# A change to a kernel

A Trainium2 kernel in raw Bass. Each change is traced through the code before it is run; then its result is given, and at the end why.

## The inputs

From the reference program:

~~~python
D_MODEL = 1024
BATCH = 1
SEQ = 256
DEPTH = 2
CHUNK = 64
Q_BLOCK = 128
N_MIXERS = 2
ATTN_HEADS = 8
ATTN_HEAD_DIM = D_MODEL // (2 * ATTN_HEADS)
ALIBI_MAX_BIAS = 8.0
MLSTM_INNER = 2 * D_MODEL
MLSTM_HEADS = 4
MLSTM_HEAD_DIM = MLSTM_INNER // MLSTM_HEADS
MLSTM_CONV = 4
QKV_BLOCK = 4
FFN_DENSE = ((8 * D_MODEL // 3 + 127) // 128) * 128
N_EXPERTS = 8
TOP_K = 2
FFN_EXPERT = 7 * D_MODEL // 2
N_ATTN_LAYERS = (DEPTH + 1) // 2
N_MLSTM_LAYERS = DEPTH // 2
NORM_EPS = 1e-6
kernel_name = 'hybrid_diffattn_mlstm_moe_trunk'
_drawn_inputs = setup_inputs
def setup_inputs(seed: int = 0) -> dict:
    key = jax.random.key(seed)
    ks = jax.random.split(key, 32)
    f32 = jnp.float32
    D, NA, NM = D_MODEL, N_ATTN_LAYERS, N_MLSTM_LAYERS
    DI, NH, DA = MLSTM_INNER, MLSTM_HEADS, ATTN_HEAD_DIM
    G = DI // QKV_BLOCK
    def nrm(k, shape, scale):
        return jax.random.normal(k, shape, f32) * scale
    b_gate = jnp.concatenate([nrm(ks[19], (NM, NH), 0.1),
                              jnp.linspace(3.0, 6.0, NH, dtype=f32)[None, :] + nrm(ks[20], (NM, NH), 0.1)], axis=-1)
    return {
        'x': nrm(ks[0], (BATCH, SEQ, D), 1.0),
        'c': nrm(ks[1], (BATCH, D), 1.0),
        'mod_w': nrm(ks[2], (DEPTH, D, 6 * D), D ** -0.5),
        'mod_b': nrm(ks[3], (DEPTH, 6 * D), 0.02),
        'norm_g': 1.0 + nrm(ks[4], (DEPTH, 4, D), 0.05),
        'attn_w_in': nrm(ks[5], (NA, D, 3 * D), D ** -0.5),
        'attn_w_out': nrm(ks[6], (NA, D, D), D ** -0.5),
        'attn_lambda': nrm(ks[7], (NA, 4, DA), 0.1),
        'attn_subln': 1.0 + nrm(ks[8], (NA, 2 * DA), 0.05),
        'ffn_w_gate': nrm(ks[9], (NA, D, FFN_DENSE), D ** -0.5),
        'ffn_w_up': nrm(ks[10], (NA, D, FFN_DENSE), D ** -0.5),
        'ffn_w_down': nrm(ks[11], (NA, FFN_DENSE, D), FFN_DENSE ** -0.5),
        'mlstm_w_in': nrm(ks[12], (NM, D, 2 * DI), D ** -0.5),
        'mlstm_conv_w': nrm(ks[13], (NM, MLSTM_CONV, DI), MLSTM_CONV ** -0.5),
        'mlstm_conv_b': nrm(ks[14], (NM, DI), 0.02),
        'mlstm_w_q': nrm(ks[15], (NM, G, QKV_BLOCK, QKV_BLOCK), QKV_BLOCK ** -0.5),
        'mlstm_w_k': nrm(ks[16], (NM, G, QKV_BLOCK, QKV_BLOCK), QKV_BLOCK ** -0.5),
        'mlstm_w_v': nrm(ks[17], (NM, G, QKV_BLOCK, QKV_BLOCK), QKV_BLOCK ** -0.5),
        'mlstm_w_gate': nrm(ks[18], (NM, 3 * DI, 2 * NH), (3 * DI) ** -0.5),
        'mlstm_b_gate': b_gate,
        'mlstm_skip': 1.0 + nrm(ks[21], (NM, DI), 0.05),
        'mlstm_norm': 1.0 + nrm(ks[22], (NM, DI), 0.05),
        'mlstm_w_out': nrm(ks[23], (NM, DI, D), DI ** -0.5),
        'moe_w_router': nrm(ks[24], (NM, D, N_EXPERTS), D ** -0.5),
        'moe_b_router': nrm(ks[25], (NM, N_EXPERTS), 0.01),
        'moe_w_gate': nrm(ks[26], (NM, N_EXPERTS, D, FFN_EXPERT), D ** -0.5),
        'moe_w_up': nrm(ks[27], (NM, N_EXPERTS, D, FFN_EXPERT), D ** -0.5),
        'moe_w_down': nrm(ks[28], (NM, N_EXPERTS, FFN_EXPERT, D), FFN_EXPERT ** -0.5),
    }
def setup_inputs(seed=0):
    import zlib
    import numpy as np
    out = dict(_drawn_inputs(seed))
    spreads = {}
    factors = {}
    for name, (base, spread) in spreads.items():
        noise = np.random.default_rng([zlib.crc32(name.encode()), seed]).standard_normal(out[name].shape)
        drawn = base * np.exp(spread * noise) if base else spread * noise
        out[name] = __import__('jax').numpy.asarray(drawn.astype(out[name].dtype))
    for name, factor in factors.items():
        out[name] = (out[name] * factor).astype(out[name].dtype)
    return out
~~~

## The kernel

This version passes the check below. Parts that the changes do not touch are left out, as marked.

~~~python
from collections import namedtuple
from contextlib import ExitStack
import concourse.bass as bass
from concourse import mybir
ALU = mybir.AluOpType
ACT = mybir.ActivationFunctionType
F32 = mybir.dt.float32
I32 = mybir.dt.int32
U32 = mybir.dt.uint32
AX_X = mybir.AxisListType.X
P = 128
D = 1024
KT = D // P
S = 256
TT = S // P
# ... lines 16 to 33 left out
SLOTS = 7
SLOT = 4096
WC = 512
DK = SLOT // D
DOWN_CHUNKS = [2, 2, 2, 4, 4, 4, 4]
UB = 4
# ... lines 40 to 59 left out
EC = 3 * FE // WC
assert NPRE % SLOTS == 0 and EC % SLOTS == 0
PRE_USES = NPRE // SLOTS
FILLS = {}
FILLS["attn"] = 1 + KT // 2
FILLS["ffn"] = FILLS["attn"] + 12 + 2 * HEADS + 2 + KT // 2 + KT // 2
FILLS["x_m"] = FILLS["ffn"] + FT + 2 + KT // 2
FILLS["qkv"] = FILLS["x_m"] + 8
FILLS["cell"] = FILLS["qkv"] + 2 * IT
FILLS["moe"] = FILLS["cell"] + 6 * MH + 2 + KT // 2 + 2
def fills_after_z(h):
    return FILLS["cell"] + (6 * h - 2 if h else 0) + 3
EJ = FE // WC
FIRST = E - 1
RANKS = [0] + [(i + 1) // 2 if i % 2 else E - i // 2 for i in range(1, E)]
STEP = WC // P
WIDTHS = [P // 2] + list(range(P, S + 1, 16))
COARSE = [P // 2, P, P + P // 2, S]
HALF = P // 2
# ... lines 79 to 84 stand in the diff
    plans = []
    for places in GROUPS:
        units = []
        for r in range(EJ):
            for i in range(len(places)):
                wide = i == 0
                units.append(Unit(i, r, wide, fill, STEP if wide else 1, turn, down, STEP if wide else 1))
                fill += units[-1].fills
                down += units[-1].downs
                turn += 0 if wide else 1
# ... lines 95 to 106 left out
CAPS = [[min(S, (2 * S // RANKS[p] + 15) // 16 * 16) for p in places] for places in GROUPS]
ANY_BASE = [0, len(GROUPS[0])]
# ... lines 109 to 117 left out
def trunk(nc, a, out):
    with ExitStack() as ctx:
        def sb(name, shape, dt=F32):
            return ctx.enter_context(nc.sbuf_tensor(name, shape, dt))
        def sem(name):
            return ctx.enter_context(nc.semaphore(name))
# ... lines 124 to 134 left out
        slot_iota = sb("slot_iota", [P, S])
# ... lines 136 to 188 left out
        at = [0]
        def area(n, first=None):
# ... lines 191 to 239 left out
        picked = sb("picked", [P, 2, 4, 6])
        xq = area(KT * 448, 2048).rearrange("p (k s) -> p k s", k=KT)
        ehw = area(STEP * S).rearrange("p (k s) -> p k s", k=STEP)
        hn = area(2 * WC).rearrange("p (b n) -> p b n", b=2)
        ehn = area(2 * STEP * HALF).rearrange("p (b k s) -> p b k s", b=2, k=STEP)
        ytw = area(KT * S)
        yn = area(3 * WC).rearrange("p (i n) -> p i n", i=3)
        scat_w = area(TT * S).rearrange("p (t s) -> p t s", t=TT)
        scat_n = area(3 * S).rearrange("p (i s) -> p i s", i=3)
# ... lines 249 to 260 left out
        selw_n = ytw[:, TT * S:TT * S + TT * 3 * P].rearrange("p (t i s) -> p t i s", t=TT, i=3)
        sel_g = scratch[:, 0:TT * 448].rearrange("p (t s) -> p t s", t=TT)
        ps = ctx.enter_context(nc.psum_tensor("ps", [P, 8, 512], F32))
# ... lines 264 to 281 left out
        u_full = sem("u_full")
# ... lines 283 to 315 left out
        gates_full = sem("gates_full")
# ... lines 317 to 344 left out
        filled = sem("filled")
        silued = sem("silued")
        mulled = sem("mulled")
        turned = sem("turned")
        copied = sem("copied")
        down_full = sem("down_full")
        added = sem("added")
# ... lines 352 to 355 left out
        group_added = sem("group_added")
# ... lines 357 to 364 left out
        any_weighed = sem("any_weighed")
        any_turned = sem("any_turned")
        any_scattered = sem("any_scattered")
        any_y = sem("any_y")
# ... lines 369 to 374 stand in the diff
        def z_in(h):
            return xm[:, MK * h:MK * (h + 1), PAD:PAD + S]
        def head_weights(h):
            k = k_in[:, MK * h:MK * (h + 1), :].rearrange("p k s -> p (k s)")
            return k[:, 0:384], k[:, 384:768]
        def weights(matrix, first, n):
# ... lines 381 to 386 left out
            if matrix in ("attn_out", "down", "mlstm_out"):
                return w.rearrange("(k p) n -> p k n", p=P)[:, first:first + n, :]
            return w.rearrange("(k p) n -> p k n", p=P)[:, :, first:first + n]
        def slot_up(s, n=WC):
# ... lines 391 to 393 left out
        order = {(m, f): i for i, (m, f, n, r) in enumerate(PLAN)}
        read_by = []
        n_mod = n_down = n_y = 0
        for m, f, n, r in PLAN:
            j = f // WC
# ... lines 399 to 466 left out
        def pool_program(pool):
# ... lines 468 to 497 left out
            pool.affine_select(out=block4[:], in_=block4[:], compare_op=ALU.is_ge, fill=0.0, base=3,
                               pattern=[[4, P // 4]], channel_multiplier=-1)
            pool.iota(slot_iota[:], pattern=[[1, S]], base=0, channel_multiplier=0,
# ... lines 501 to 505 left out
            def power(src, dst, width):
                pool.wait_ge(var_ready, powers.next())
                pool.tensor_tensor(dst, src, exponent[:, 0:width], ALU.pow).then_inc(rstd_ready, 1)
# ... lines 509 to 516 left out
            power(var16, rstd16, TT * HEADS)
            output_and_input_powers()
            output_and_input_powers()
            pool.wait_ge(u_free, FILLS["x_m"])
            pool.memset(xm[:, :, 0:PAD], 0.0).then_inc(consts, 1)
# ... lines 522 to 528 stand in the diff
                    block4[:].unsqueeze(1).unsqueeze(3).broadcast_to([P, 3, P // 4, 4]),
                    ALU.mult).then_inc(bd_ready, 1)
            for h in range(MH):
                power(var, rstd, TT)
            output_and_input_powers()
            for t in range(TT):
                tile_power(t)
        def act_program(act):
# ... lines 537 to 540 left out
            act.dma_start(lam_in[:], a["attn_lambda"][0].unsqueeze(0).broadcast_to([P, 4, DA])).then_inc(lam_loaded, 16)
# ... lines 542 to 566 left out
            act.dma_start(b_gates[:], a["mlstm_b_gate"].broadcast_to([P, 2 * MH])).then_inc(small_loaded, 16)
            act.dma_start(b_router[:], a["moe_b_router"].broadcast_to([P, E])).then_inc(small_loaded, 16)
            act.wait_ge(consts, 1)
            act.wait_ge(u_free, 1)
            act.activation(cond[:, :, 31], c_cols, ACT.Silu).then_inc(cond_ready, 1)
# ... lines 572 to 613 left out
            for ft in range(FT):
                act.wait_ge(u_full, u + ft + 1)
                act.activation(hid[:, ft, :], ps[:, (u + ft) % UB, 0:S], ACT.Silu).then_inc(silu_ready, 1)
# ... lines 617 to 625 left out
            for h in range(MH):
# ... lines 627 to 632 left out
                act.activation(z_in(h), z_in(h), ACT.Silu).then_inc(silu_ready, 1)
# ... lines 634 to 640 left out
            def expert(e, width):
# ... lines 642 to 645 left out
                if tiles == 1:
                    for j in range(EJ + 1):
                        if j < EJ:
# ... lines 649 to 651 left out
                            act.activation(hx[0:width, j % 2, 0:WC], ps[0:width, 2 * (j % 2)], ACT.Silu).then_inc(silu_moe, STEP)
                        if j:
                            m = j - 1
                            act.wait_ge(turn_full, step_count(e, m))
                            act.activation(eh[:, STEP * m:STEP * j, 0:width],
                                           ps[:, 6 + m % 2].rearrange("p (c s) -> p c s", c=STEP)[:, :, 0:width],
                                           ACT.Copy).then_inc(turn_free, STEP)
                else:
                    for ft in range(ET):
                        act.wait_ge(step_full, ft_count(e, ft))
                        act.activation(eh[:, ft, 0:width], ps[:, ft % UB, 0:width], ACT.Silu).then_inc(silu_moe, 1)
                    act.nop().then_inc(turn_free, ET)
                act.wait_ge(freed, e * EC + (SLOTS + EC))
                for st in range(tiles):
                    for n in range(tiles):
                        r = second_half(sw[st]) if n else slice(0, sw[st])
# ... lines 668 to 676 stand in the diff
                            act.wait_ge(filled, u.fill + ft + 1)
                            if ft == 0 and u.round:
                                last = units[n // EJ * (u.round - 1)]
                                act.wait_ge(down_full, last.down + last.downs)
                            act.activation(ehw[:, ft], ps[:, (u.fill + ft) % UB, 0:S], ACT.Silu).then_inc(silued, 1)
                    else:
# ... lines 683 to 695 stand in the diff
                        hidden(units[s])
                    if s == 0:
                        act.wait_ge(group_turned, g + 1)
                        act.activation(scat_w, ps[:, 4].rearrange("p (t s) -> p t s", t=TT), ACT.Copy)
                        narrow = len(GROUPS[g]) - 1
                        act.activation(scat_n[:, 0:2], ps[:, 5].rearrange("p (i s) -> p i s", i=2), ACT.Copy)\
                            .then_inc(group_scat, 1 if narrow > 2 else 2)
                        if narrow > 2:
                            act.activation(scat_n[:, 2], ps[:, 6, 0:S], ACT.Copy).then_inc(group_scat, 1)
                    if s and not units[s - 1].wide:
                        turned_hidden(units[s - 1])
                for st in range(TT):
                    act.wait_ge(y_turned, 4 * g + 2 * st + 1)
                    act.activation(yw[:, st, 0:512], ps[:, 2 * st], ACT.Copy).then_inc(yw_act, 1)
            def any_group(g):
                units = UNITS[g]
                for s, u in enumerate(units):
                    v = ANY_UNIT[g] + s
                    for ft in range(STEP):
                        act.wait_ge(any_full, STEP * v + ft + 1)
                        if ft == 0 and s >= 2:
                            act.wait_ge(any_down, STEP * (v - 1))
                        act.activation(eha[v % 2][:, ft], ps[:, ft, 0:S], ACT.Silu).then_inc(any_silu, 1)
                for i, cap in enumerate(CAPS[g]):
# ... lines 720 to 725 left out
                    for st in range(tiles):
                        for half in range(2):
                            ins = act.activation(any_yw[0:sw[st], st, half * 512:(half + 1) * 512], ps[0:sw[st], 2 * st + half],
                                                 ACT.Copy)
                    ins.then_inc(any_copied, 1)
            def groups(wide):
                for g in range(2):
# ... lines 733 to 739 stand in the diff
            for t in range(TT):
                act.activation(xn[:, t], y_sum[:, t], ACT.Square, accum_out=sq_sum[:, t:t + 1]).then_inc(sq_ready, 1)
        def shape_of(width):
            return (width + P - 1) // P, [min(width - t, P) for t in range(0, width, P)]
        def second_half(sw):
            return slice(P // 2, P // 2 + sw) if sw <= P // 2 else slice(0, sw)
        def down_banks(g, s):
            return (0, 1, 2, 3) if UNITS[g][s + 1].turn % 2 else (0, 1, 3, 2)
        def ft_count(e, ft):
            return e * ET + (2 + ft + 1)
        def step_count(e, j):
            return ft_count(e, STEP * j + STEP - 1)
        def by_width(eng, e, body, widths):
            n = eng.value_load(counts[0:1, e:e + 1] if isinstance(e, int) else counts[0:1, bass.ds(e, 1)],
                               min_val=0, max_val=S)
            def choose(wider):
                if len(wider) == 1:
                    body(e, wider[0])
                    return
                half = len(wider) // 2
                with eng.If(n > wider[half - 1]):
                    choose(wider[half:])
                    eng.nop()
                with eng.Else():
                    choose(wider[:half])
                    eng.nop()
            with eng.If(n > widths[0]):
                choose(widths[1:])
                eng.nop()
            with eng.Else():
                body(e, widths[0])
                eng.nop()
        def pe_program(pe):
            u = Count()
            reads = Count()
            def bank():
                n = u.next()
                if n > UB:
                    pe.wait_ge(u_free, n - UB)
# ... lines 779 to 816 left out
            def transposes(src, ready, before):
                fills = [bank() for _ in range(KT // 2)]
                for t in range(TT):
                    pe.wait_ge(ready, before + t + 1)
                    for i, b in enumerate(fills):
# ... lines 822 to 824 left out
                        if t == TT - 1:
                            ins.then_inc(u_full, 1)
            def transposes_x(n):
                transposes(xn, xn_ready, TT * n)
            def broadcast_gate(diagonals):
                pe.wait_ge(diag_ready, diagonals)
                for i in range(2):
                    b = bank()
                    pe.matmul(b, ones[:], scratch[:, i * 512:(i + 1) * 512], start=True, stop=True).then_inc(u_full, 1)
            def project(matrix, chunks, lhs, free):
                pe.wait_ge(t_free, free)
                last = chunks[-1][0] + chunks[-1][1] - 1
                for first, n in chunks:
# ... lines 838 to 847 left out
                    if matrix == "mlstm_out":
                        ins.then_inc(freed, SLOTS - len(chunks) + 1 if first == 0 else 1)
# ... lines 850 to 860 left out
            ins.then_inc(u_full, 1)
# ... lines 862 to 871 left out
            for j in range(6):
                i = chunk("attn_in", j * WC)
                w = slot_up(i % SLOTS)
                for g in range(2):
# ... lines 876 to 882 left out
                    ins.then_inc(u_full, 1)
# ... lines 884 to 891 left out
            def scores(h):
                for c in range(2):
# ... lines 894 to 896 left out
                    pe.matmul(b[:, P:3 * P], qT[r, h, P:2 * P], kT[r, h, :], start=True, stop=True).then_inc(u_full, 1)
            def turn(h):
# ... lines 899 to 930 left out
            for j in range(6):
                n = min(WC, FF - j * WC)
                ig, iu = chunk("gate", j * WC), chunk("up", j * WC)
                wg, wu = slot_up(ig % SLOTS, n), slot_up(iu % SLOTS, n)
                for c in range(n // P):
# ... lines 936 to 938 left out
                    ins.then_inc(u_full, 1)
# ... lines 940 to 945 left out
            first = 0
# ... lines 947 to 953 left out
            def mlstm_in(j):
                i = chunk("mlstm_in", j * WC)
                w = slot_up(i % SLOTS)
                for g in range(2):
# ... lines 958 to 960 left out
                    ins.then_inc(u_full, 1)
            for j in range(4):
                mlstm_in(j)
            def gate_products(t):
                pe.wait_ge(u_free, FILLS["qkv"] + 2 * (t + 1))
# ... lines 966 to 971 left out
                ins.then_inc(gates_full, 1)
            for t in range(IT):
# ... lines 974 to 980 left out
                pe.matmul(b[:, S + P:2 * S], xt[:, P:S], blocks[:, 2], start=True, stop=True).then_inc(u_full, 1)
                b = bank()
                pe.matmul(b[:, 0:S], blocks[:, 0], xc[:, t], start=True, stop=True)
                pe.matmul(b[:, S:2 * S], blocks[:, 1], xc[:, t], start=True, stop=True).then_inc(u_full, 1)
# ... lines 985 to 990 left out
            ins.then_inc(gates_full, 1)
# ... lines 992 to 998 left out
            def m_scores(h):
# ... lines 1000 to 1006 left out
                ins.then_inc(u_full, 1)
            def m_values(h, scored):
# ... lines 1009 to 1013 left out
                ins.then_inc(u_full, 1)
# ... lines 1015 to 1019 left out
            def m_turn(h):
                pe.wait_ge(hh_ready, h + 1)
                for g in range(2):
# ... lines 1023 to 1027 left out
                    ins.then_inc(u_full, 1)
# ... lines 1029 to 1057 left out
            def expert(e, width):
                tiles, sw = shape_of(width)
                wide = max(width, P)
# ... lines 1061 to 1077 left out
                def step(j):
# ... lines 1079 to 1082 left out
                    wg, wu = slot_up((2 * j) % SLOTS), slot_up((2 * j + 1) % SLOTS)
# ... lines 1084 to 1091 left out
                    ins.then_inc(step_full, STEP)
                def turn(j, chunks_read):
# ... lines 1094 to 1100 left out
                    ins.then_inc(turn_full, STEP)
                def hidden_tile(ft):
# ... lines 1103 to 1106 left out
                    if ft >= UB:
                        pe.wait_ge(hx_ready, ft_count(e, ft - UB))
# ... lines 1109 to 1136 left out
                if tiles == 1:
                    for j in range(EJ):
                        step(j)
                        if j:
                            turn(j - 1, 4 if j == 1 else 2)
                    pe.wait_ge(scat_ready, e + 1)
                    down(0)
                    turn(EJ - 1, 0)
# ... lines 1145 to 1156 left out
                        for st in range(tiles):
                            ins = pe.matmul(ps[:, 4 + 2 * t + n], scat[0:sw[st], st, t * P:(t + 1) * P],
                                            ye[0:sw[st], st, n * 512:(n + 1) * 512], start=(st == 0), stop=(st == tiles - 1))
                ins.then_inc(spread, 1)
            pe.wait_ge(u_free, u.n)
# ... lines 1162 to 1170 stand in the diff
                owed = [0]
                def arrived(s, part):
                    c = GROUP_CHUNK[g][(s, part)]
                    pe.wait_ge(landed[c % SLOTS], 16 * (PRE_USES + c // SLOTS + 1))
                    return slot_up(c % SLOTS) if part < 2 else slot_down(c % SLOTS)
                def free_owed(ins):
                    if owed[0]:
                        ins.then_inc(freed, owed[0])
                        owed[0] = 0
                def gather():
                    pe.wait_ge(group_sel, g + 1)
                    for k in range(KT):
                        if k >= UB:
                            pe.wait_ge(group_x, KT * g + k - UB + 1)
                        for t in range(TT):
                            ins = pe.matmul(ps[:, k % UB, 0:base + w], xn[:, t, k * P:(k + 1) * P], sel_g[:, t, 0:base + w],
                                            start=(t == 0), stop=(t == TT - 1))
                        ins.then_inc(group_gathered, 1)
                def turn_selections():
                    pe.wait_ge(group_selw, g + 1)
                    if g:
                        pe.wait_ge(group_added, g)
                    else:
                        pe.wait_ge(y_added, 2)
                    for st in range(TT):
                        for t in range(TT):
                            ins = pe.transpose(ps[:, 4, st * S + t * P:st * S + (t + 1) * P],
                                               selw_w[:, t, st * P:(st + 1) * P], ident[:])
                            if st == t == 0:
                                free_owed(ins)
                    for i in range(narrow):
                        for t in range(TT):
                            ins = pe.transpose(ps[:, 5 + i // 2, (i % 2) * S + t * P:(i % 2) * S + (t + 1) * P],
                                               selw_n[:, t, i], ident[:])
                    ins.then_inc(group_turned, 1)
                def step(s):
                    u = units[s]
                    wg, wu = arrived(s, 0), arrived(s, 1)
                    if u.wide:
                        for ft in range(STEP):
                            if u.fill + ft >= UB:
                                pe.wait_ge(mulled, u.fill + ft - UB + 1)
                            for half, ws in enumerate((wg, wu)):
                                dst = ps[:, (u.fill + ft) % UB, half * S:half * S + w]
                                for k in range(KT):
                                    if s == ft == half == 0:
                                        pe.wait_ge(group_x, KT * g + max(k, u.fill % UB + UB) + 1)
                                    ins = pe.matmul(dst, ws[:, k, ft * P:(ft + 1) * P], xq[:, k, base:base + w],
                                                    start=(k == 0), stop=(k == KT - 1))
# ... lines 1220 to 1225 stand in the diff
                            pe.wait_ge(mulled, u.fill - UB + 1)
                        for k in range(KT):
                            x_k = xq[:, k, HALF * i:HALF * (i + 1)]
                            ins = pe.matmul(ps[0:HALF, u.fill % UB], x_k, wg[:, k, :], start=(k == 0), stop=(k == KT - 1))
                            if k == 0:
                                free_owed(ins)
                            ins = pe.matmul(ps[HALF:P, u.fill % UB], x_k, wu[:, k, :], start=(k == 0), stop=(k == KT - 1))
                        ins.then_inc(filled, 1)
                    owed[0] += 2
                def turn(s):
                    u = units[s]
                    pe.wait_ge(mulled, u.fill + 1)
                    if u.turn >= 2:
                        pe.wait_ge(copied, u.turn - 1)
# ... lines 1240 to 1246 stand in the diff
                            free_owed(ins)
                    ins.then_inc(turned, 1)
                def down(s):
                    u = units[s]
                    wd = arrived(s, 2)
                    if u.down:
                        pe.wait_ge(added, u.down)
                    if u.wide:
                        pe.wait_ge(mulled, u.fill + u.fills)
                        for b in down_banks(g, s):
                            if b >= 2:
                                pe.wait_ge(copied, units[s + 1].turn + (1 if b == down_banks(g, s)[-1] else 0))
                            for half in range(2):
                                dt = 2 * b + half
                                for k in range(STEP):
                                    ins = pe.matmul(ps[:, 4 + b, half * S:half * S + w], wd[:, k, dt * P:(dt + 1) * P],
                                                    ehw[:, k, 0:w], start=(k == 0), stop=(k == STEP - 1))
# ... lines 1264 to 1269 stand in the diff
                            for half in range(2):
                                ins = pe.matmul(ps[half * HALF:(half + 1) * HALF, 4 + u.turn % 2], ehn[:, u.turn % 2, k],
                                                wd[:, k, half * 512:(half + 1) * 512], start=(k == 0), stop=(k == STEP - 1))
                                if k == half == 0:
                                    free_owed(ins)
                        ins.then_inc(down_full, 1)
                    owed[0] += 1
                def turn_wide_output():
                    pe.wait_ge(mulled, units[-1].fill + units[-1].fills)
                    last = units[n - 1 - narrow]
                    pe.wait_ge(added, last.down + last.downs)
                    for st in range(tiles):
                        for dt in range(KT):
                            b = 2 * st + dt // 4
                            ins = pe.transpose(ps[:, b, (dt % 4) * P:(dt % 4 + 1) * P],
                                               ytw[:, dt * S + st * P:dt * S + (st + 1) * P], ident[:])
                            if st == dt == 0:
                                free_owed(ins)
                            if dt % 4 == 3:
# ... lines 1289 to 1300 stand in the diff
                        for half in range(2):
                            for st in range(tiles):
                                ins = pe.matmul(ps[:, 4 + 2 * t + half], scat_w[:, st, t * P:(t + 1) * P],
                                                yw[:, st, half * 512:(half + 1) * 512], start=False, stop=(st == tiles - 1))
                    ins.then_inc(group_spread, 1)
                gather()
                for s in range(n + 2):
# ... lines 1308 to 1311 left out
                    if 1 <= s <= n and not units[s - 1].wide:
                        turn(s - 1)
# ... lines 1314 to 1317 left out
            def any_group(g):
# ... lines 1319 to 1327 left out
                def free_owed(ins):
                    if owed[0]:
                        ins.then_inc(freed, owed[0])
                        owed[0] = 0
                def gather(i):
                    m = ANY_BASE[g] + i
                    pe.wait_ge(any_sel, m + 1)
                    for k in range(KT):
                        if KT * m + k >= UB:
                            pe.wait_ge(any_x, KT * m + k - UB + 1)
# ... lines 1338 to 1341 left out
                def step(s):
# ... lines 1343 to 1347 left out
                    for ft in range(STEP):
                        if s:
                            pe.wait_ge(any_hidden, STEP * (base + s - 1) + ft + 1)
# ... lines 1351 to 1358 left out
                def down(s):
                    w = CAPS[g][units[s].member]
                    wd = arrived(s, 2)
                    pe.wait_ge(any_hidden, STEP * (base + s + 1))
                    for b in range(UB):
                        if s:
                            pe.wait_ge(any_added, UB * (base + s - 1) + b + 1)
# ... lines 1366 to 1374 left out
                def spread_member(i):
# ... lines 1376 to 1387 left out
                    for st in range(tiles):
                        for dt in range(KT):
                            first = offset[i] + st * P
                            ins = pe.transpose(ps[0:sw[st], 2 * st + dt // 4, (dt % 4) * P:(dt % 4 + 1) * P],
                                               ya[:, dt, first:first + sw[st]], ident[:])
# ... lines 1393 to 1395 left out
                    for t in range(TT):
                        for half in range(2):
                            for st in range(tiles):
                                ins = pe.matmul(ps[:, 4 + 2 * t + half], any_scat[0:sw[st], st, t * P:(t + 1) * P],
                                                any_yw[0:sw[st], st, half * 512:(half + 1) * 512],
# ... lines 1401 to 1404 left out
                for s in range(n + 2):
                    if s < n:
                        step(s)
                    if s >= 2:
# ... lines 1409 to 1420 stand in the diff
            steps = Count()
            u = Count()
            powers = Count()
            xs = Count()
# ... lines 1425 to 1429 left out
            def full():
                n = u.next()
                dve.wait_ge(u_full, n)
                return ps[:, (n - 1) % UB]
            def mod_chunk(layer, j, n):
                i = order[(f"mod{layer}", j * WC)]
# ... lines 1436 to 1447 left out
            def modulation(n, first, last):
# ... lines 1449 to 1454 left out
                dve.tensor_tensor(c(modc), turned, c(mod_b), ALU.add).then_inc(t_free, 1)
# ... lines 1456 to 1458 left out
            def variance(t):
                dve.wait_ge(sq_ready, sums.next())
                dve.tensor_scalar(var[:, t:t + 1], sq_sum[:, t:t + 1], 1.0 / D, EPS, ALU.mult, ALU.add).then_inc(var_ready, 1)
# ... lines 1462 to 1479 left out
            def add_output(y, t, power, in_psum):
# ... lines 1481 to 1489 left out
                dve.tensor_tensor(x[:, t], x[:, t], scratch, ALU.add).then_inc(x_new, 1)
# ... lines 1491 to 1501 left out
            dve.tensor_reduce(lam_s, lam_in[:, 0:4:2], AX_X, ALU.add).then_inc(lam_ready, 1)
# ... lines 1503 to 1576 left out
            dve.tensor_scalar(var16, sq16, 1.0 / HD, EPS, ALU.mult, ALU.add).then_inc(var_ready, 1)
# ... lines 1578 to 1623 left out
            for t in range(IT):
                b = full()
                if t >= 2:
                    dve.wait_ge(gates_full, t - 1)
# ... lines 1628 to 1634 left out
            dve.wait_ge(u_full, u.n)
            dve.memset(gates_T, 0.0).then_inc(gates_T_clear, 1)
            dve.wait_ge(gates_T_clear, 1)
            dve.wait_ge(gates_full, IT)
# ... lines 1639 to 1642 left out
            dve.wait_ge(gates_full, IT + 1)
# ... lines 1644 to 1661 left out
            def exponents(h):
# ... lines 1663 to 1673 left out
                dve.tensor_tensor(m_sum, cumf[:, :, h], run_max, ALU.add).then_inc(rmax_ready, 1)
# ... lines 1675 to 1691 left out
            def outputs(h):
# ... lines 1693 to 1703 left out
                dve.tensor_scalar(var, mean_var[:, :, 1], EPS, None, ALU.add).then_inc(var_ready, 1)
# ... lines 1705 to 1792 left out
            def pick_group(g):
                for i, p in enumerate(GROUPS[g]):
                    which = dve.value_load(order_e[0:1, p:p + 1], min_val=0, max_val=E - 1)
                    ins = dve.tensor_copy(picked[:, g, i], per_e[:, bass.ds(which, 1), :].rearrange("p a n -> p (a n)"))
                ins.then_inc(group_picked, 1)
                dve.wait_ge(group_picked, g + 1)
            def select(e):
# ... lines 1800 to 1803 left out
                for t in range(TT):
                    dve.tensor_scalar(sel[:, t], slot_iota[:], cur[:, t:t + 1], cur[:, 2 + t:3 + t], ALU.is_equal, ALU.mult)
                    ins = dve.tensor_scalar(selw[:, t], slot_iota[:], cur[:, t:t + 1], cur[:, 4 + t:5 + t],
                                            ALU.is_equal, ALU.mult)
                ins.then_inc(sel_ready, 1)
            def select_group(g):
                pick_group(g)
                base = HALF * (len(GROUPS[g]) - 1)
                for t in range(TT):
                    for i in range(1, len(GROUPS[g])):
                        dve.tensor_scalar(sel_g[:, t, HALF * (i - 1):HALF * i], slot_iota[:, 0:HALF], picked[:, g, i, t:t + 1],
                                          picked[:, g, i, 2 + t:3 + t], ALU.is_equal, ALU.mult)
# ... lines 1816 to 1840 stand in the diff
                            dve.wait_ge(silued, u.fill + ft + 1)
                            dve.tensor_tensor(ehw[:, ft], ehw[:, ft], ps[:, (u.fill + ft) % UB, S:2 * S], ALU.mult)\
# ... lines 1843 to 1850 stand in the diff
                        last = units[s - members]
                        dve.wait_ge(added, last.down + last.downs)
                    elif u.wide:
# ... lines 1854 to 1864 stand in the diff
                    if s >= 2:
                        sums(s - 2)
                    if s == 4 and g == 0:
                        select_group(1)
# ... lines 1869 to 1872 left out
                if g:
                    dve.wait_ge(group_added, g)
                for t in range(TT):
                    for c in range(2):
                        r = slice(c * 512, (c + 1) * 512)
                        ins = dve.tensor_tensor(y_sum[:, t, r], y_sum[:, t, r], ps[:, 4 + 2 * t + c], ALU.add)
                return ins
            def any_group(g):
# ... lines 1881 to 1886 left out
                for i, w in enumerate(CAPS[g]):
# ... lines 1888 to 1892 left out
                    for k in range(KT):
                        dve.wait_ge(any_gathered, KT * m + k + 1)
                        dve.tensor_scalar(xa[:, k, offset[i]:offset[i] + w], ps[:, k % UB, 0:w], mul_c[:, 3, k:k + 1],
                                          modc[:, 1, 24 + k:25 + k], ALU.mult, ALU.add).then_inc(any_x, 1)
                def sums(s):
# ... lines 1898 to 1900 left out
                    if u.round:
                        dve.wait_ge(any_added, UB * (base + s - len(CAPS[g]) + 1))
                    for b in range(UB):
                        dve.wait_ge(any_down, UB * (base + s) + b + 1)
                        dst = y[:, 2 * b:2 * b + 2]
                        part = ps[:, 4 + b].rearrange("p (h s) -> p h s", h=2)[:, :, 0:CAPS[g][i]]
                        if u.round:
                            dve.tensor_tensor(dst, dst, part, ALU.add).then_inc(any_added, 1)
                        else:
                            dve.tensor_copy(dst, part).then_inc(any_added, 1)
# ... lines 1911 to 1935 left out
            def expert(e, width):
# ... lines 1937 to 1944 left out
                if tiles == 1:
                    for j in range(EJ):
                        dve.wait_ge(silu_moe, step_count(e, j))
                        dve.tensor_tensor(hx[0:width, j % 2, 0:WC], hx[0:width, j % 2, 0:WC],
                                          ps[second_half(width), 2 * (j % 2) + 1], ALU.mult).then_inc(hx_ready, STEP)
                else:
                    for ft in range(ET):
                        dve.wait_ge(silu_moe, ft_count(e, ft))
                        dve.tensor_tensor(eh[:, ft, 0:width], eh[:, ft, 0:width], ps[:, ft % UB, S:S + width],
# ... lines 1954 to 1956 left out
                if tiles == 1:
                    dve.wait_ge(freed, e * EC + (SLOTS + EC))
                    dve.tensor_copy(ye[0:width, 0, 512:1024], ps[second_half(width), 5]).then_inc(half_ready, 1)
# ... lines 1960 to 1963 left out
                for t in range(TT):
                    for c in range(2):
                        r = slice(c * 512, (c + 1) * 512)
                        ins = dve.tensor_tensor(y_sum[:, t, r], y_sum[:, t, r], ps[:, 4 + 2 * t + c], ALU.add)
                ins.then_inc(y_added, 1)
            select(0)
            def groups(wide):
                dve.wait_ge(y_added, 2)
                if wide:
                    any_group(0)
                    any_group(1)
# ... lines 1975 to 1982 stand in the diff
                variance(t)
            for t in range(TT):
                add_output(y_sum[:, t], t, powers.n - 1 + t, False)
        silu_moe = sem("silu_moe")
# ... lines 1987 to 2028 left out
~~~

## The check

Each version is built for the chip and then run in the instruction-level simulator with its race detector on. The run must end, and the outputs must be finite and agree with the reference within bounds. A version can fail by a data race, a semaphore race, a deadlock, NaN or inf, wrong values, a read of memory that it has not written, or a refusal by the build. The simulator fills memory that was never written with NaN and refuses most reads of bytes that still belong to an earlier tile.

## Change 1, to the kernel above

~~~diff
--- before.py
+++ after.py
@@ -79,6 +79,8 @@
 THIRD = RANKS.index(3)
 GROUPS = [[RANKS.index(r) for r in places] for places in ([1, 3, 5, 7], [2, 4, 6])]
 WIDE_WIDTHS = list(range(P, S + 1, 16))
+QUARTER = P // 4
+SLIM_FROM = [2, 1]
 Unit = namedtuple("Unit", "member round wide fill fills turn down downs")
 def plan_groups():
     fill = turn = down = 0
@@ -369,6 +371,7 @@
         any_copied = sem("any_copied")
         any_spread = sem("any_spread")
         any_summed = sem("any_summed")
+        quarters_spread = sem("quarters_spread")
         moe_done = sem("moe_done")
         def y_banks(t):
             return ps[:, 4 + 2 * t:6 + 2 * t].rearrange("p b n -> p (b n)")
@@ -522,7 +525,7 @@
             pool.wait_ge(small_loaded, 16 * 2)
             for t in range(IT):
                 if t >= 2:
-                    pool.wait_ge(gates_full, t - 1)
+                    pool.wait_ge(u_full, FILLS["qkv"] + 2 * (t - 1))
                 pool.tensor_tensor(
                     bd[:, t % 2].rearrange("p m (g o) -> p m g o", o=4),
                     qkv_blocks[:, :, t, :].unsqueeze(2).broadcast_to([P, 3, P // 4, 4]),
@@ -668,9 +671,10 @@
                         src = ps[r, 4 + 2 * st + n]
                         ins = act.activation(ye[0:sw[st], st, n * 512:(n + 1) * 512], src, ACT.Copy)
                 ins.then_inc(ye_ready, 1)
-            def group(g):
+            def group(g, slim):
                 units = UNITS[g]
                 n = len(units)
+                columns = lambda u: S if slim and u.member >= SLIM_FROM[g] else WC
                 def hidden(u):
                     if u.wide:
                         for ft in range(STEP):
@@ -683,13 +687,15 @@
                         act.wait_ge(filled, u.fill + 1)
                         if u.turn >= 2:
                             act.wait_ge(turned, u.turn - 1)
-                        act.activation(hn[0:HALF, u.turn % 2], ps[0:HALF, u.fill % UB], ACT.Silu).then_inc(silued, 1)
+                        act.activation(hn[0:HALF, u.turn % 2, 0:columns(u)], ps[0:HALF, u.fill % UB, 0:columns(u)],
+                                       ACT.Silu).then_inc(silued, 1)
                 def turned_hidden(u):
                     act.wait_ge(turned, u.turn + 1)
                     earlier = [v for v in units if not v.wide and v.turn == u.turn - 2]
                     for v in earlier:
                         act.wait_ge(down_full, v.down + v.downs)
-                    act.activation(ehn[:, u.turn % 2].rearrange("p k s -> p (k s)"), ps[:, 6 + u.turn % 2, 0:STEP * HALF],
+                    size = columns(u) // 2
+                    act.activation(ehn[:, u.turn % 2].rearrange("p k s -> p (k s)")[:, 0:size], ps[:, 6 + u.turn % 2, 0:size],
                                    ACT.Copy).then_inc(copied, 1)
                 for s in range(n + 1):
                     if s < n:
@@ -733,7 +739,7 @@
                     if wide:
                         any_group(g)
                     else:
-                        group(g)
+                        by_width(act, GROUPS[g][SLIM_FROM[g]], lambda e, width: group(g, width <= QUARTER), [QUARTER, HALF])
             by_width(act, 0, expert, COARSE)
             by_width(act, THIRD, lambda e, width: groups(width > HALF), [HALF, S])
             act.wait_ge(moe_done, 1)
@@ -1162,9 +1168,10 @@
             pe.nop().then_inc(step_full, 2)
             pe.nop().then_inc(turn_full, 2)
             pe.wait_ge(counts_ready, 1)
-            def group(g, w):
+            def group(g, w, slim):
                 units = UNITS[g]
                 n = len(units)
+                is_slim = lambda u: slim and u.member >= SLIM_FROM[g]
                 narrow = len(GROUPS[g]) - 1
                 base = HALF * narrow
                 tiles, sw = shape_of(w)
@@ -1220,6 +1227,18 @@
                                     if ft == half == k == 0:
                                         free_owed(ins)
                             ins.then_inc(filled, 1)
+                    elif is_slim(u):
+                        first = HALF * (u.member - 1)
+                        if u.fill >= UB:
+                            pe.wait_ge(mulled, u.fill - UB + 1)
+                        for k in range(KT):
+                            for q in range(4):
+                                ins = pe.matmul(ps[QUARTER * q:QUARTER * (q + 1), u.fill % UB, 0:S],
+                                                xq[:, k, first:first + QUARTER], (wg, wu)[q // 2][:, k, q % 2 * S:(q % 2 + 1) * S],
+                                                start=(k == 0), stop=(k == KT - 1))
+                                if k == q == 0:
+                                    free_owed(ins)
+                        ins.then_inc(filled, 1)
                     else:
                         i = u.member - 1
                         if u.fill >= UB:
@@ -1240,7 +1259,7 @@
                     if s >= 2:
                         pe.wait_ge(added, units[s - 2].down + units[s - 2].downs)
                     pe.wait_ge(group_scat, 2 * (g + 1))
-                    for c in range(STEP):
+                    for c in range(STEP // 2 if is_slim(u) else STEP):
                         ins = pe.transpose(ps[:, 6 + u.turn % 2, c * HALF:(c + 1) * HALF],
                                            hn[0:HALF, u.turn % 2, c * P:(c + 1) * P], ident[0:HALF, 0:HALF])
                         if c == 0:
@@ -1264,6 +1283,17 @@
                                     if dt == k == 0:
                                         free_owed(ins)
                             ins.then_inc(down_full, 1)
+                    elif is_slim(u):
+                        pe.wait_ge(copied, u.turn + 1)
+                        for k in range(STEP):
+                            first = k % 2 * HALF + k // 2 * QUARTER
+                            for q in range(4):
+                                ins = pe.matmul(ps[QUARTER * q:QUARTER * (q + 1), 4 + u.turn % 2, 0:S],
+                                                ehn[:, u.turn % 2].rearrange("p k s -> p (k s)")[:, first:first + QUARTER],
+                                                wd[:, k, q * S:(q + 1) * S], start=(k == 0), stop=(k == STEP - 1))
+                                if k == q == 0:
+                                    free_owed(ins)
+                        ins.then_inc(down_full, 1)
                     else:
                         pe.wait_ge(copied, u.turn + 1)
                         for k in range(STEP):
@@ -1289,12 +1319,27 @@
                                 ins.then_inc(y_turned, 3 if tiles == 1 and dt == KT - 1 else 1)
                 def spread_outputs():
                     pe.wait_ge(added, units[-1].down + units[-1].downs)
-                    for t in range(TT):
-                        for i in range(narrow):
+                    first_slim = SLIM_FROM[g] - 1 if slim else narrow
+                    for i in range(first_slim):
+                        for t in range(TT):
                             for half in range(2):
                                 r = slice(half * HALF, (half + 1) * HALF)
-                                pe.matmul(ps[:, 4 + 2 * t + half], scat_n[r, i, t * P:(t + 1) * P], yn[r, i],
-                                          start=(i == 0), stop=False)
+                                ins = pe.matmul(ps[:, 4 + 2 * t + half], scat_n[r, i, t * P:(t + 1) * P], yn[r, i],
+                                                start=(i == 0), stop=False)
+                    if slim:
+                        for phase in range(2):
+                            if phase:
+                                ins.then_inc(quarters_spread, 1)
+                                pe.wait_ge(quarters_spread, g + 1)
+                            for i in range(first_slim, narrow):
+                                for t in range(TT):
+                                    for half in range(2):
+                                        q = 2 * half + phase
+                                        r = slice(q * QUARTER, (q + 1) * QUARTER)
+                                        ins = pe.matmul(ps[:, 4 + 2 * t + half, phase * S:(phase + 1) * S],
+                                                        scat_n[r, i, t * P:(t + 1) * P], yn[r, i, 0:S], start=(i == phase == 0), stop=False)
+                    else:
+                        ins.then_inc(quarters_spread, 1)
                     pe.wait_ge(yw_act, 2 * (g + 1))
                     pe.wait_ge(yw_dve, 2 * (g + 1))
                     for t in range(TT):
@@ -1409,12 +1454,14 @@
                         down(s - 2)
                 for i in range(len(CAPS[g])):
                     spread_member(i)
+            def by_wide(g, slim):
+                by_width(pe, GROUPS[g][0], lambda e, width: group(g, width, slim), WIDE_WIDTHS)
             def groups(wide):
                 for g in range(2):
                     if wide:
                         any_group(g)
                     else:
-                        by_width(pe, GROUPS[g][0], lambda e, width: group(g, width), WIDE_WIDTHS)
+                        by_width(pe, GROUPS[g][SLIM_FROM[g]], lambda e, width: by_wide(g, width <= QUARTER), [QUARTER, HALF])
             by_width(pe, 0, expert, WIDTHS)
             by_width(pe, THIRD, lambda e, width: groups(width > HALF), [HALF, S])
         def dve_program(dve):
@@ -1816,25 +1863,27 @@
                     ins = dve.tensor_scalar(sel_g[:, t, base:base + S], slot_iota[:], picked[:, g, 0, t:t + 1],
                                             picked[:, g, 0, 2 + t:3 + t], ALU.is_equal, ALU.mult)
                 ins.then_inc(group_sel, 1)
-            def weigh_group(g):
+            def weigh_group(g, slim):
                 for t in range(TT):
                     for i in range(1, len(GROUPS[g])):
-                        dve.tensor_scalar(selw_n[:, t, i - 1].rearrange("p (c s) -> p c s", c=2),
-                                          slot_iota[:, 0:HALF].unsqueeze(1).broadcast_to([P, 2, HALF]), picked[:, g, i, t:t + 1],
-                                          picked[:, g, i, 4 + t:5 + t], ALU.is_equal, ALU.mult)
+                        copies = 4 if slim and i >= SLIM_FROM[g] else 2
+                        dve.tensor_scalar(selw_n[:, t, i - 1].rearrange("p (c s) -> p c s", c=copies),
+                                          slot_iota[:, 0:P // copies].unsqueeze(1).broadcast_to([P, copies, P // copies]),
+                                          picked[:, g, i, t:t + 1], picked[:, g, i, 4 + t:5 + t], ALU.is_equal, ALU.mult)
                     ins = dve.tensor_scalar(selw_w[:, t], slot_iota[:], picked[:, g, 0, t:t + 1],
                                             picked[:, g, 0, 4 + t:5 + t], ALU.is_equal, ALU.mult)
                 ins.then_inc(group_selw, 1)
-            def group(g):
+            def group(g, slim):
                 units = UNITS[g]
                 n = len(units)
+                columns = lambda u: S if slim and u.member >= SLIM_FROM[g] else WC
                 members = len(GROUPS[g])
                 cols = HALF * (members - 1) + S
                 for k in range(KT):
                     dve.wait_ge(group_gathered, KT * g + k + 1)
                     dve.tensor_scalar(xq[:, k, 0:cols], ps[:, k % UB, 0:cols], mul_c[:, 3, k:k + 1], modc[:, 1, 24 + k:25 + k],
                                       ALU.mult, ALU.add).then_inc(group_x, 1)
-                weigh_group(g)
+                weigh_group(g, slim)
                 def products(u):
                     if u.wide:
                         for ft in range(STEP):
@@ -1843,8 +1892,8 @@
                                 .then_inc(mulled, 1)
                     else:
                         dve.wait_ge(silued, u.fill + 1)
-                        h = hn[0:HALF, u.turn % 2]
-                        dve.tensor_tensor(h, h, ps[HALF:P, u.fill % UB], ALU.mult).then_inc(mulled, 1)
+                        h = hn[0:HALF, u.turn % 2, 0:columns(u)]
+                        dve.tensor_tensor(h, h, ps[HALF:P, u.fill % UB, 0:columns(u)], ALU.mult).then_inc(mulled, 1)
                 def sums(s):
                     u = units[s]
                     if u.round:
@@ -1854,11 +1903,12 @@
                         dve.wait_ge(group_turned, g + 1)
                     for i, b in enumerate(down_banks(g, s) if u.wide else [u.turn % 2]):
                         dve.wait_ge(down_full, u.down + i + 1)
-                        y = ytw[:, b * 512:(b + 1) * 512] if u.wide else yn[:, u.member - 1]
+                        y = ytw[:, b * 512:(b + 1) * 512] if u.wide else yn[:, u.member - 1, 0:columns(u)]
+                        part = ps[:, 4 + b] if u.wide else ps[:, 4 + b, 0:columns(u)]
                         if u.round:
-                            dve.tensor_tensor(y, y, ps[:, 4 + b], ALU.add).then_inc(added, 1)
+                            dve.tensor_tensor(y, y, part, ALU.add).then_inc(added, 1)
                         else:
-                            dve.tensor_copy(y, ps[:, 4 + b]).then_inc(added, 1)
+                            dve.tensor_copy(y, part).then_inc(added, 1)
                 for s in range(n + 2):
                     if s < n:
                         products(units[s])
@@ -1975,8 +2025,9 @@
                     dve.wait_ge(any_summed, ANY_BASE[1] + len(CAPS[1]))
                     dve.nop().then_inc(moe_done, 1)
                 else:
-                    group(0).then_inc(group_added, 1)
-                    group(1).then_inc(moe_done, 1)
+                    for g, done in enumerate((group_added, moe_done)):
+                        by_width(dve, GROUPS[g][SLIM_FROM[g]], lambda e, width: group(g, width <= QUARTER).then_inc(done, 1),
+                                 [QUARTER, HALF])
             by_width(dve, 0, expert, COARSE)
             by_width(dve, THIRD, lambda e, width: groups(width > HALF), [HALF, S])
             for t in range(TT):
~~~

### Trace

1. Hunks in order.
- Constants `QUARTER` = 32 and `SLIM_FROM = [2, 1]`.
- New semaphore `quarters_spread`.
- Pool's wait before writing `bd[:, t % 2]` moves from `gates_full` to `u_full`.
- ACT `group(g, slim)`: narrower `hn`, `ehn` and PSUM slices. `by_width` is added around it.
- PE `group(g, w, slim)`: slim forms of `step`, `turn`, `down` and `spread_outputs`, over banks 0-3 (fill), 6-7 (turn), 4-5 (down) and 4-7 (spread). `by_wide` is nested.
- DVE: four copies in `selw_n`, narrower products and sums, and `by_width` with the closing increment moved inside.

2. Pool wait. Iteration t overwrites the `bd` half that iteration t-2 read. Does `u_full >= FILLS["qkv"] + 2*(t-1)` cover those reads? In the printed lines, iteration t' uses `blocks[:, 2]` before one `u_full` increment and `blocks[:, 0]`, `blocks[:, 1]` before the next. Iteration t-2 therefore ends at FILLS["qkv"] + 2(t-2) + 2 = FILLS["qkv"] + 2(t-1). For t=2 that is qkv+2, the end of t=0. The last t gives the end of IT-3. `FILLS["qkv"]` is `x_m + 8`, and four `mlstm_in` calls make two fills each. `gate_products` uses the same base. Its products are omitted, so no `bd` read there can be checked; the printed `blocks` uses all precede the increment. Matmuls complete in program order, as the Trainium skill's TensorE page states, so an increment on the last covers the earlier ones.

3. Who is slim? GROUPS[0] has ranks 1,3,5,7 and `SLIM_FROM` 2 tests rank 5, so members 2 and 3 (ranks 5,7) are slim. GROUPS[1] has ranks 2,4,6 and index 1 tests rank 4, so members 1 and 2 are slim. Rank order within each group is by count, as the `THIRD` test already requires, so each later member has at most 32 tokens. All three engines test the same `counts` cell with `[QUARTER, HALF]`, so they choose alike. `choose(widths[1:])` has length one and runs the body at HALF. That bound holds because rank 3 is at most 64 on this path.

4. Slim `step`. The k loop runs 0..7 and q 0..3. Output is partitions 32q..32q+31, columns 0:256. The stationary operand is `xq[:, k, first:first+32]` with `first = 64*(member-1)`. q=0,1 take gate columns 0:256 and 256:512; q=2,3 take up columns. Does the `start` of q=1 at k=0 destroy q=0? The PSUM page puts the zero region at bank times the quadrants written, and each q owns one quadrant. Each q's K is 128, so these are column tiles, which may share a bank. Partition 96 is a legal column position. `free_owed` is on k=q=0 and `filled` on the last, which are different instructions.

5. ACT writes `hn[0:64, b, 0:256]` from partitions 0:64. DVE multiplies by partitions 64:128. Row 0-31 gate columns 0:256 meet up rows 64-95 columns 0:256; row 32-63 meets 96-127. The halves match. `filled`, `silued` and `mulled` still rise by one per narrow unit.

6. Slim `turn`: c = 0,1. Transpose c puts row half r, hidden chunk 2r+c, at columns 64c+32r. ACT copies `size` = 256//2 = 128 columns, exactly those written. `down` reads `first = k % 2 * 64 + k // 2 * 32`: k=0→0, k=1→64, k=2→32, k=3→96. With k = 2r+c that is 64c+32r. It agrees, and nothing unwritten is read.

7. Slim `down`: quadrant q of bank 4+turn%2 receives output columns 256q..256q+255 from `wd[:, k, q*256:...]`. DVE moves `ps[:, 4 + b, 0:256]` to `yn[:, member-1, 0:256]`. In round 0 it is a copy and later an add, at the same width. `part` for wide units equals the former operand. The `added` and `down_full` counts do not change.

8. `weigh_group` with `copies` = 4: out is [P,4,32], input is iota 0:32 broadcast. After `turn_selections` the transposed `scat_n` row 32c+s holds slot s for every c. Slots reach at most 31. Every column of `selw_n` is written.

9. `spread_outputs`, group 0 slim: `first_slim` = 1. i=0 starts banks 4..7 with 64-row pieces, half 0 in banks 4,6 and half 1 in banks 5,7. Phase 0 for i=1,2: q=0 rows 0-31 into banks 4,6, q=2 rows 64-95 into 5,7, columns 0:256. Phase 1: q=1 rows 32-63 and q=3 rows 96-127, columns 256:512. Column offset half*512+phase*256 = 256q matches step 7. `start=(i == phase == 0)` is false for i≥1, so these accumulate on i=0's set bits.

10. Group 1 slim: `first_slim` = 0, so `ins` comes first from phase 0. i=0, phase 0 starts each bank once, clearing bits of the whole bank on all quadrants and setting columns 0:256. Would phase 1 with start False add to stale data in 256:512? The bits there are clear, so the first write overwrites and i=1 adds. The wide matmuls then find all 512 columns set. No partial sum is lost.

11. Row-tile conflict: the PSUM page warns that two TensorE writes from different row tiles of one tiling mode into one bank and quadrant collide. Rows 0-31 and 32-63 both target bank 4. Between phases stands `ins.then_inc(quarters_spread, 1)` on the last phase 0 matmul and `pe.wait_ge(quarters_spread, g + 1)`. Ordered completion makes that cover all of phase 0. Within a phase each bank sees one row tile. The 64-row piece before phase 0 and the 128-row wide product after phase 1 are in other tiling modes than the 32-row pieces, so neither makes such a pair with them.

12. `quarters_spread` counts: a nonslim group adds one in the `else`, a slim one adds one at phase 1. Group 0 leaves 1 and group 1 waits for 2, met only by its own increment. `ins` is defined in the nonslim case since `first_slim = narrow` ≥ 2. The loop reorder there (i outside t) keeps one start per bank.

13. DVE closing: `group(...).then_inc(done, 1)` runs inside each branch with `done` current, giving `group_added` 1 and `moe_done` 1. `select_group(1)` is traced in both branches of group 0 but executed once. `hn` reuse is still guarded by `turned`, and `ehn` by `down_full` of turn-2. `counts` was already read late by PE for GROUPS[1][0], so it stays live.

14. Build cost: PE code for the groups doubles (nine widths times two), with one more semaphore and a few more register loads. The totals lie in omitted lines, and nothing printed shows a limit reached.

15. Weighing: no fault follows from the printed lines. The riskiest new access is the pair of row tiles sharing banks 4-7 in `spread_outputs`, closed by `pe.wait_ge(quarters_spread, g + 1)`. The remaining doubt is build resources and the unseen `gate_products` body. The forecast is that the version passes.

Verdict before the run: it passes the check (chance of passing: 84 in 100).

### Result

The version passed the check. It also gave the right result on a Trainium2 chip.

## Why change 1 passed

A near version failed with a data race:

~~~text
PsumBankConflict: PSUM bank conflict (core 0): PE WRITE(ps) and the earlier PE WRITE(ps) both use PSUM bank 4, partitions 0-31, and nothing orders them: the earlier instruction is PE instruction #3429 and engine PE is only synchronized with PE instructions through #3410. PSUM collision: two Tensor Engine matmuls from different row tiles (stationary operands at SBUF partitions 0 and 32, tiling mode 32x128) write the same PSUM bank quadrant (partitions 0-127 and 0-127) without ordering. The PE array runs different row tiles of one tiling mode concurrently; on trn2 this is NRT error 1004 (PSUM_COLLISION) at 4 or more fp32 columns per matmul and silently wrong sums at 1-2 columns.
[cut]
~~~

From that version to this one:

~~~diff
--- before.py
+++ after.py
@@ -372,4 +372,5 @@
         any_spread = sem("any_spread")
         any_summed = sem("any_summed")
+        quarters_spread = sem("quarters_spread")
         moe_done = sem("moe_done")
         def y_banks(t):
@@ -1319,16 +1320,25 @@
                 def spread_outputs():
                     pe.wait_ge(added, units[-1].down + units[-1].downs)
-                    for t in range(TT):
-                        for i in range(narrow):
-                            if slim and i + 1 >= SLIM_FROM[g]:
-                                for q in range(4):
-                                    r = slice(q * QUARTER, (q + 1) * QUARTER)
-                                    pe.matmul(ps[:, 4 + 2 * t + q // 2, q % 2 * S:(q % 2 + 1) * S],
-                                              scat_n[r, i, t * P:(t + 1) * P], yn[r, i, 0:S], start=(i == 0), stop=False)
-                            else:
-                                for half in range(2):
-                                    r = slice(half * HALF, (half + 1) * HALF)
-                                    pe.matmul(ps[:, 4 + 2 * t + half], scat_n[r, i, t * P:(t + 1) * P], yn[r, i],
-                                              start=(i == 0), stop=False)
+                    first_slim = SLIM_FROM[g] - 1 if slim else narrow
+                    for i in range(first_slim):
+                        for t in range(TT):
+                            for half in range(2):
+                                r = slice(half * HALF, (half + 1) * HALF)
+                                ins = pe.matmul(ps[:, 4 + 2 * t + half], scat_n[r, i, t * P:(t + 1) * P], yn[r, i],
+                                                start=(i == 0), stop=False)
+                    if slim:
+                        for phase in range(2):
+                            if phase:
+                                ins.then_inc(quarters_spread, 1)
+                                pe.wait_ge(quarters_spread, g + 1)
+                            for i in range(first_slim, narrow):
+                                for t in range(TT):
+                                    for half in range(2):
+                                        q = 2 * half + phase
+                                        r = slice(q * QUARTER, (q + 1) * QUARTER)
+                                        ins = pe.matmul(ps[:, 4 + 2 * t + half, phase * S:(phase + 1) * S],
+                                                        scat_n[r, i, t * P:(t + 1) * P], yn[r, i, 0:S], start=(i == phase == 0), stop=False)
+                    else:
+                        ins.then_inc(quarters_spread, 1)
                     pe.wait_ge(yw_act, 2 * (g + 1))
                     pe.wait_ge(yw_dve, 2 * (g + 1))
~~~

The risky place is `spread_outputs`. With `slim`, the members from `SLIM_FROM[g]` on are contracted in 32-row pieces, so `scat_n[r, i, ...]` with rows 0-31 and with rows 32-63 are two row tiles. Both write bank 4 for t = 0, the first in columns 0:256 and the second in 256:512, on all 128 partitions. The TensorE guide quoted on the skill's PSUM page says different row tiles may not access one bank at the same time; disjoint columns do not help.

The near version issued q = 0 and then q = 1 with no wait between them. Its message names that kind of pair: bank 4, stationary operands at partitions 0 and 32, tiling mode 32x128. The group is not named.

This version issues q = 0 and 2 in phase 0 and q = 1 and 3 in phase 1. `ins.then_inc(quarters_spread, 1)` sits on the last phase 0 matmul, and `pe.wait_ge(quarters_spread, g + 1)` precedes phase 1. Matmuls complete in program order, so that increment covers all of phase 0. A non-slim group also adds one, so group 1's wait for 2 can be met only by its own increment. Within one phase each bank sees a single row tile. The 64-row pieces and the 128-row wide products are in other tiling modes than the 32-row pieces next to them in the same bank.

The trace in hindsight. Step 11 decided it: it found rows 0-31 and 32-63 in bank 4 and closed the pair with the `quarters_spread` wait. Step 12 confirmed the counts, and steps 9 and 10 the columns and start flags. The chunk formula 64c + 32r, the slim members (2 and 3 of group 0, 1 and 2 of group 1) and the nine widths recount correctly. Steps 2 and 14 rested partly on left-out lines: the body of `gate_products`, and the totals of code, semaphores and registers. The passing build settles step 14's doubt about space, and the clean check with a right chip result leaves no sign of a fault in the moved Pool wait. The near message shows that 32-row matmuls did run in the simulator.

To carry over. When a change cuts the contraction of matmuls into 32-row pieces that add into one PSUM bank, list the row tile of each write per bank and quadrant. Look for a semaphore wait or an explicit drain between writes of different row tiles of one tiling mode, even where their columns are disjoint.
